# Depthwise causal convolution rewritten as a two-phase (even/odd) three-product form, with its gating, buffers and layer-norm read-out

A Trainium2 kernel in raw Bass, reviewed for correctness before it was run.

## The reference

~~~python
import jax, jax.numpy as jnp
from jax import lax
import numpy as np
D_MODEL = 1024
BATCH = 1
SEQ = 1024
DEPTH = 1
CONV_DIM = D_MODEL
CONV_KERNEL = 31
POOL_DIM = D_MODEL
POOL_WINDOWS = (2, 4, 8, 16)
N_POOL_GROUPS = len(POOL_WINDOWS)
POOL_GROUP_DIM = POOL_DIM // N_POOL_GROUPS
POOL_OUT_GROUP_DIM = D_MODEL // N_POOL_GROUPS
D_FF = 2816
FFN_KERNEL = 3
IN_COLS = 2 * CONV_DIM + POOL_DIM + 2 * D_MODEL
EPS = 1e-6
kernel_name = "hybrid_gated_conformer_pool_block"
def rmsnorm(x, g):
    xf = x.astype(jnp.float32)
    y = xf * lax.rsqrt(jnp.mean(xf * xf, axis=-1, keepdims=True) + EPS)
    return (y * g.astype(jnp.float32)).astype(x.dtype)
def layernorm(x, g, b):
    xf = x.astype(jnp.float32)
    mu = jnp.mean(xf, axis=-1, keepdims=True)
    var = jnp.mean(jnp.square(xf - mu), axis=-1, keepdims=True)
    y = (xf - mu) * lax.rsqrt(var + EPS)
    return (y * g.astype(jnp.float32) + b.astype(jnp.float32)).astype(x.dtype)
def causal_dwconv(x, w, b):
    k, c = w.shape
    xp = jnp.pad(x, ((0, 0), (k - 1, 0), (0, 0)))
    y = lax.conv_general_dilated(
        xp, w[:, None, :].astype(x.dtype), window_strides=(1,), padding="VALID",
        dimension_numbers=("NWC", "WIO", "NWC"), feature_group_count=c)
    return y + b
def conformer_conv_branch(val, gate, dw_w, dw_b, ln_g, ln_b, w_out):
    u = val * jax.nn.sigmoid(gate)
    u = causal_dwconv(u, dw_w, dw_b)
    u = layernorm(u, ln_g, ln_b)
    u = jax.nn.silu(u)
    return jnp.einsum("bsc,cd->bsd", u, w_out)
def pool_branch(u, w_groups, scale):
    b, s, _ = u.shape
    uf = u.astype(jnp.float32).reshape(b, s, N_POOL_GROUPS, POOL_GROUP_DIM)
    cs = jnp.cumsum(uf, axis=1)
    pos1 = jnp.arange(1, s + 1, dtype=jnp.float32)[None, :, None]
    outs = []
    for g, w in enumerate(POOL_WINDOWS):
        c = cs[:, :, g]
        lag = jnp.pad(c[:, : s - w], ((0, 0), (w, 0), (0, 0)))
        cnt = jnp.minimum(pos1, float(w))
        outs.append((c - lag) / cnt - uf[:, :, g])
    pooled = jnp.stack(outs, axis=2).astype(u.dtype)
    y = jnp.einsum("bsgc,gcd->bsgd", pooled, w_groups).reshape(b, s, D_MODEL)
    return y * scale
def gdfn(h, w_up, dw_w, dw_b, w_down):
    u = jnp.einsum("bsd,df->bsf", h, w_up)
    u = causal_dwconv(u, dw_w, dw_b)
    a, g = jnp.split(u, 2, axis=-1)
    return jnp.einsum("bsf,fd->bsd", jax.nn.gelu(a) * g, w_down)
def setup_inputs(seed: int = 0) -> dict:
    key = jax.random.key(seed)
    ks = jax.random.split(key, 20)
    f32 = jnp.float32
    nrm = lambda k, shape: jax.random.normal(k, shape, f32)
    L, D = DEPTH, D_MODEL
    return {
        "x": nrm(ks[0], (BATCH, SEQ, D)),
        "w_in": nrm(ks[1], (L, D, IN_COLS)) * D ** -0.5,
        "b_in": nrm(ks[2], (L, IN_COLS)) * 0.02,
        "conv_dw_w": nrm(ks[3], (L, CONV_KERNEL, CONV_DIM)) * CONV_KERNEL ** -0.5,
        "conv_dw_b": nrm(ks[4], (L, CONV_DIM)) * 0.02,
        "conv_ln_g": 1.0 + 0.05 * nrm(ks[5], (L, CONV_DIM)),
        "conv_ln_b": 0.02 * nrm(ks[6], (L, CONV_DIM)),
        "conv_w_out": nrm(ks[7], (L, CONV_DIM, D)) * CONV_DIM ** -0.5,
        "pool_w": nrm(ks[8], (L, N_POOL_GROUPS, POOL_GROUP_DIM, POOL_OUT_GROUP_DIM)) * POOL_GROUP_DIM ** -0.5,
        "pool_scale": 1.0 + 0.05 * nrm(ks[9], (L, D)),
        "mix_w_out": nrm(ks[10], (L, D, D)) * D ** -0.5,
        "norm_mix": 1.0 + 0.05 * nrm(ks[11], (L, D)),
        "ffn_w_up": nrm(ks[12], (L, D, 2 * D_FF)) * D ** -0.5,
        "ffn_dw_w": nrm(ks[13], (L, FFN_KERNEL, 2 * D_FF)) * FFN_KERNEL ** -0.5,
        "ffn_dw_b": nrm(ks[14], (L, 2 * D_FF)) * 0.02,
        "ffn_w_down": nrm(ks[15], (L, D_FF, D)) * D_FF ** -0.5,
        "norm_ffn": 1.0 + 0.05 * nrm(ks[16], (L, D)),
        "norm_final": 1.0 + 0.05 * nrm(ks[17], (D,)),
    }
def reference(x, w_in, b_in, conv_dw_w, conv_dw_b, conv_ln_g, conv_ln_b, conv_w_out,
              pool_w, pool_scale, mix_w_out, norm_mix, ffn_w_up, ffn_dw_w, ffn_dw_b,
              ffn_w_down, norm_ffn, norm_final):
    c0 = CONV_DIM
    c1 = 2 * CONV_DIM
    c2 = c1 + POOL_DIM
    c3 = c2 + D_MODEL
    for l in range(DEPTH):
        h = rmsnorm(x, norm_mix[l])
        proj = jnp.einsum("bsd,dc->bsc", h, w_in[l]) + b_in[l]
        conv_val, conv_gate = proj[..., :c0], proj[..., c0:c1]
        pool_in = proj[..., c1:c2]
        gate_a = jax.nn.sigmoid(proj[..., c2:c3])
        gate_b = jax.nn.sigmoid(proj[..., c3:])
        ya = conformer_conv_branch(conv_val, conv_gate, conv_dw_w[l], conv_dw_b[l],
                                   conv_ln_g[l], conv_ln_b[l], conv_w_out[l])
        yb = pool_branch(pool_in, pool_w[l], pool_scale[l])
        merged = gate_a * ya + gate_b * yb
        x = x + jnp.einsum("bsd,de->bse", merged, mix_w_out[l])
        h = rmsnorm(x, norm_ffn[l])
        x = x + gdfn(h, ffn_w_up[l], ffn_dw_w[l], ffn_dw_b[l], ffn_w_down[l])
    return rmsnorm(x, norm_final)
_drawn_inputs = setup_inputs
def setup_inputs(seed=0):
    import zlib
    import numpy as np
    out = dict(_drawn_inputs(seed))
    spreads = {}
    factors = {'b_in': 6.445,
     'conv_dw_b': 4.413,
     'conv_ln_g': 2.858,
     'conv_ln_b': 8.0,
     'ffn_dw_b': 4.066,
     'pool_scale': 3.492,
     'norm_ffn': 2.711}
    for name, (base, spread) in spreads.items():
        noise = np.random.default_rng([zlib.crc32(name.encode()), seed]).standard_normal(out[name].shape)
        drawn = base * np.exp(spread * noise) if base else spread * noise
        out[name] = __import__('jax').numpy.asarray(drawn.astype(out[name].dtype))
    for name, factor in factors.items():
        out[name] = (out[name] * factor).astype(out[name].dtype)
    return out
~~~

## The kernel before

This version passed the check below.

Parts that the change does not touch are left out, as marked.

~~~python
EPS = 1e-6
P = 128
SEQ = 1024
HALF = SEQ // 2
PARTS = 4
PART = SEQ // PARTS
DM = 1024
KT = DM // P
TAPS = 31
PAD = TAPS - 1
WINDOWS = (2, 4, 8, 16)
NG = len(WINDOWS)
WPAD = max(WINDOWS)
D_FF = 2816
FT = D_FF // P
CH = 8 * P
PLAIN = 2
BLOCK = 4 * HALF
_cols = {}
_n = 0
for _name, _w in (("norm_mix", KT), ("b_in", 5 * KT), ("conv_w", KT * TAPS), ("conv_b", KT), ("ln_g", KT),
                  ("ln_b", KT), ("scale", KT), ("norm_ffn", KT), ("norm_final", KT),
                  ("ffn_w", 2 * FT * 3), ("ffn_b", 2 * FT), ("edge", NG * WPAD)):
    _cols[_name] = _n
    _n += _w
NPAR = _n
START = tuple((x[0], int(x[1])) for x in (
# ... lines 28 to 32 left out
CHUNK, TURN = {}, {}
# ... lines 34 to 38 left out
N_PAIRS, T_PAIRS = CHUNK["a", PAIR0] - 2 * PAIR0, TURN["a", PAIR0] - 2 * PAIR0
N_OUT = 5 * KT
N_MIX = N_OUT + KT
N_FFN = N_MIX + 2 * KT
N_UP = 2 * PLAIN
NCHUNKS = N_FFN + N_UP
PRODUCTS = ("W11*B11", "S2*T2", "S1*T1", "S3*T3", "W12*B21", "W22*T4", "S4*B22")
NP7 = len(PRODUCTS)
P1, P6, P5, P7, P2, P4, P3 = range(NP7)
FIRST_DOWN = NP7 * (FT - PLAIN)
RING = 8
DKT = FT // 2
N_DOWN = 4 * DKT
EXTRA_AT, EXTRAS = 3 * DKT, 6
G_SLOTS = 14
def operand(p, j=0):
    return NP7 * (p - PLAIN) + j
POSTS = ("u2", "u3", "c22", "c21", "c12")
# ... lines 57 to 70 left out
BESIDE = {2: ["glu0"], 4: ["w0", "w1"], 5: ["glu1"], 8: ["lo0", "cs0"], 9: ["glu2"], 12: ["lo1", "cs1", "w2"],
# ... lines 72 to 75 left out
def build(nc, xT, wstream, wffn, pool_w, params, outT):
# ... lines 77 to 80 left out
    ACT = mybir.ActivationFunctionType
    ALU = mybir.AluOpType
    MEAN_AT = 5
    SUMMED1 = 4
    FINAL = ((0, HALF), (HALF, HALF + PART), (HALF + PART, SEQ))
    BY_POOL = 2
    ctx = ExitStack()
    with ctx:
        def sb(name, cols, dt=f32):
            return ctx.enter_context(nc.sbuf_tensor(name, [P, cols], dt))
        def two_views(name_f32, name_f32r, cols):
            with nc.sbuf_tensor(name_f32, [P, cols], f32) as plain:
                pass
            return plain, sb(name_f32r, cols, f32r)
        def sem(name):
            return ctx.enter_context(nc.semaphore(name))
        def sems(*names):
            return [sem(n) for n in names]
        TS = KT * SEQ
        h_hi, h_lo = sb("h_hi", TS, f32r), sb("h_lo", TS, f32r)
        res = sb("res", TS)
        cv, cv_r = two_views("cv", "cv_r", TS)
        ga, ga_r = two_views("ga", "ga_r", TS)
        raw = sb("raw", 2 * CH)
        w_hi, w_lo = sb("w_hi", 2 * CH, f32r), sb("w_lo", 2 * CH, f32r)
        GLW = PAD + SEQ + 2
        tmp = sb("tmp", 2 * GLW + 2 * SEQ + WPAD)
        par = sb("par", NPAR)
        ones, ident = sb("ones", P), sb("ident", P)
        eps = sb("eps", 1)
        small = sb("small", 64)
        mean_w = sb("mean_w", P)
        ps = ctx.enter_context(nc.psum_tensor("ps", [P, 4 * SEQ], f32))
        def slot(n, a=0, b=SEQ):
            return ps[:, n * SEQ + a:n * SEQ + b]
        def bank(n, a=0, b=HALF):
            return ps[:, n * HALF + a:n * HALF + b]
        def tile(t, i, a=0, b=SEQ):
            return t[:, bass.ds(i * SEQ + a, b - a)]
        def span(h):
            return h * HALF, (h + 1) * HALF
        def part(p):
            return p * PART, (p + 1) * PART
        def par1(name, i):
            return par[:, bass.ds(i + _cols[name], 1)]
        csum = tmp[:, 2 * GLW:2 * GLW + SEQ]
        sgb = tmp[:, 2 * GLW + SEQ:2 * GLW + 2 * SEQ]
        def glu(c, a, n=SEQ):
            return tmp[:, bass.ds((c % 2) * GLW + a, n)]
        sq = [tmp[:, i * GLW:i * GLW + SEQ] for i in range(2)]
        diag = tmp[:, 0:SEQ]
        def sq2(t):
            return sq[1][:, t % 2 * HALF:(t % 2 + 1) * HALF]
        def up_kept(t, s):
            return t[:, 6 * SEQ + s * CH:6 * SEQ + (s + 1) * CH]
        NORM2_AT = {KT + 1: (0, 1, 2), KT + 2: (3, 4), KT + 3: (5, 6), KT + 4: (7,)}
        raw_ffn = [tmp[:, 0:BLOCK], res[:, 0:BLOCK]]
        raw_down = [tmp[:, 0:BLOCK], raw[:, 0:BLOCK]]
        w_sum = [tmp[:, 3 * SEQ + 64 + i * HALF:3 * SEQ + 64 + (i + 1) * HALF] for i in range(2)]
        acc_a = [raw[:, 0:SEQ], tile(res, 2), tile(res, 4)]
        acc_b = [raw[:, SEQ:2 * SEQ], tile(res, 3), tile(res, 5)]
        v1 = [res[:, 6 * SEQ + i * HALF:6 * SEQ + (i + 1) * HALF] for i in range(2)]
        u2, u3 = (res[:, 7 * SEQ + i * HALF:7 * SEQ + (i + 1) * HALF] for i in range(2))
        g_in = [tmp[:, (2 + i) * SEQ:(3 + i) * SEQ] for i in range(2)]
        def four(t, i, h=None):
            if h is None:
                return t[:, i * SEQ:i * SEQ + BLOCK].rearrange("p (k n) -> p k n", k=4)
# ... lines 148 to 162 left out
        G_HOME = ("B11", "T2", "T1", "T3", "B21", "T4", "B22")
        G_FREE = (P1, P6, P5, P7, P2, P4, P3)
# ... lines 165 to 183 left out
        XW = WPAD + SEQ
# ... lines 185 to 189 left out
        GW = 4 * P
# ... lines 191 to 193 left out
        xre_loaded = sem("xre_loaded")
        x_loaded = [[sem(f"x_loaded{p}{q}") for q in range(2 if p == 0 else 1)] for p in range(PARTS)]
        raw_loaded = [sem(f"raw_loaded{s}") for s in range(2)]
        split_go, w_hi_done, w_split, w_used = sems("split_go", "w_hi_done", "w_split", "w_used")
        consts, act_go, root_ready = sems("consts", "act_go", "root_ready")
        inverted = sem("inverted")
        s1_half, s1_out, pool_mm = sems("s1_half", "s1_out", "pool_mm")
        var_done, std_done, diag_done, bc_done = sems("var_done", "std_done", "diag_done", "bc_done")
        NORM_TILES = (PARTS * (PART // P,)) + (KT, HALF // P, HALF // P, HALF // P, PART // P, PART // P)
        def norm(i, names):
            return {"nth": i + 1, "diags": sum(NORM_TILES[:i])} | {n: sem(f"norm{i}_{n}") for n in names}
        n1 = [norm(p, ("sq_a", "val", "hi", "lo_v") + extra)
              for p, extra in enumerate((("sum", "sq_v"), ("sum",)) + (PARTS - 2) * (("sum", "lo_p"),))]
        pads, sums, pw_hi_done, pw_lo_done, p_mean, p_hi, p_lo = sems(
            "pads", "sums", "pw_hi_done", "pw_lo_done", "p_mean", "p_hi", "p_lo")
        val_out, glu_done, conv_tap, conv_last, cv_done, cs_done, gb_done = sems(
            "val_out", "glu_done", "conv_tap", "conv_last", "cv_done", "cs_done", "gb_done")
        ln = norm(PARTS, ("mean", "d", "sq", "sum", "n", "z"))
        h_used, z_hi, z_lo = sems("h_used", "z_hi", "z_lo")
        co_a, co_m, co_hi, co_lo = sems("co_a", "co_m", "co_hi", "co_lo")
        x1_done = sem("x1_done")
        n2_sq, n2_sum = sems("n2_sq", "n2_sum")
        n2 = [norm(PARTS + 1 + h, ("val", "hi", "lo_v", "lo_p")) for h in range(2)]
        x1_loaded = sem("x1_kept_most")
        x1_back = [sem(f"x1_back{i}") for i in range(2)]
        x1_last = sem("x1_kept_last")
        t_sum, t_hi, t_lo = sems("t_sum", "t_hi", "t_lo")
        f_raw = [sem(f"f_raw{i}") for i in range(2)]
        f_sum, f_whi, f_wlo, f_used = sems("f_sum", "f_whi", "f_wlo", "f_used")
        f_v1, f_post = sems("f_v1", "f_post")
        f_acca, f_accb, f_ca1, f_ca, f_cb1, f_cb, f_gelu, f_g = sems(
# ... lines 225 to 231 left out
        x1_kept = nc.dram_tensor("x1_kept", (KT * P, SEQ), f32, kind="Internal").ap()
        g_dram = nc.dram_tensor("g_kept", (FT * P, SEQ), f32, kind="Internal").ap()
        block = ctx.enter_context(nc.Block())
        def wait(eng, s, v):
            if not (isinstance(v, int) and v <= 0):
                eng.wait_ge(s, v)
        def out_of(turn):
            return 2 * turn + 2
        @block.sync
        def _(sp):
# ... lines 242 to 249 left out
            load_x(0)
            sp.dma_start(par[:, 0:KT], params[:, 0:KT]).then_inc(gain_loaded, 16)
            load_weights(0)
            load_x(1)
            load_weights(1)
            load_x(2)
            load_x(3)
            sp.dma_start(par[:, KT:], params[:, KT:]).then_inc(par_loaded, 16)
            with sp.Fori(1, NCHUNKS // 2) as i:
                for s in range(2):
                    sp.wait_ge(w_split, 2 * i + s - 1)
                    sp.dma_start(raw[:, s * CH:(s + 1) * CH],
                                 wstream[bass.ds((2 * i + s) * P, P), :]).then_inc(raw_loaded[s], 16)
            o_d = outT.rearrange("(k p) n -> p k n", p=P)
            def ffn_weights(b, dst, n):
                sp.wait_ge(f_wlo, n)
                sp.dma_start(dst, wffn[b * P:(b + 1) * P, :]).then_inc(f_raw[b % 2], 16)
            def keep_g(p):
                sp.wait_ge(f_g, p + 1)
                sp.dma_start(g_dram[p * P:(p + 1) * P, :], acc_b[p % 3]).then_inc(g_kept[p % 3], 16)
            def load_g(f):
                sp.wait_ge(g_kept[f % 3], 16 * (f // 3 + 1))
# ... lines 272 to 325 left out
        def _(pool):
# ... lines 327 to 331 left out
            pool.affine_select(out=ident[:, :], in_=ident[:, :], compare_op=ALU.not_equal, fill=1.0,
                               base=0, pattern=[[-1, P]], channel_multiplier=1).then_inc(consts, 1)
            def split(n, s, i):
                pool.wait_ge(raw_loaded[s], 16 * (i + 1))
                wait(pool, w_used, n - 1)
                pool.sem_inc(split_go, 1)
                r, hi, lo = (t[:, s * CH:(s + 1) * CH] for t in (raw, w_hi, w_lo))
                pool.tensor_scalar(hi, r, 1.0, 0.0, ALU.mult, ALU.add).then_inc(w_hi_done, 1)
                pool.wait_ge(w_hi_done, n + 1)
                pool.tensor_tensor(lo, r, hi.bitcast(f32), ALU.subtract).then_inc(w_split, 1)
            def beside(what, i):
                if what == "glu":
                    pool.wait_ge(val_out, i + 1)
                    pool.wait_ge(s1_out, out_of(TURN["g", i]))
                    if i == 0:
                        pool.wait_ge(pads, 3)
                    pool.tensor_tensor(glu(i, PAD), glu(i, PAD), tile(cv, i), ALU.mult).then_inc(glu_done, 1)
                if what == "cs":
                    pool.wait_ge(cv_done, i + 1)
                    wait(pool, cs_done, i)
                    pool.tensor_tensor(csum, csum, tile(cv, i), ALU.add).then_inc(cs_done, 1)
                if what == "gb":
                    pool.wait_ge(s1_out, out_of(TURN["b", i]))
                    pool.tensor_tensor(tile(res, i), sgb, tile(res, i), ALU.mult).then_inc(gb_done, 1)
                if what == "lo":
                    wait(pool, pool_mm, 2 * i)
                    for j in range(2):
                        pool.wait_ge(p_hi, 2 * i + j + 1)
                        pool.tensor_tensor(pp_lo[j], px[j][:, WPAD:], pp_hi[j].bitcast(f32), ALU.subtract).then_inc(p_lo, 1)
                if what == "w":
                    pool.wait_ge(pw_loaded, 16)
                    wait(pool, pool_mm, 2 * (i - 1))
                    r = pw_raw[:, i * GW:(i + 1) * GW]
                    pool.tensor_scalar(pw_hi[i % 2], r, 1.0, 0.0, ALU.mult, ALU.add).then_inc(pw_hi_done, 1)
                    pool.wait_ge(pw_hi_done, i + 1)
                    pool.tensor_tensor(pw_lo[i % 2], r, pw_hi[i % 2].bitcast(f32), ALU.subtract).then_inc(pw_lo_done, 1)
            LOOSE = max(BESIDE) // 2 + 1
            for n in range(2):
                split(n, n, 0)
            def low_halves(z, a, b, bufs, ks=range(1, KT, 2)):
                for k in ks:
                    pool.wait_ge(z["hi"], k + 1)
                    val = bufs[k % 4] if bufs else tile(res, k, a, b)
                    pool.tensor_tensor(tile(h_lo, k, a, b), val, tile(h_hi, k, a, b).bitcast(f32),
                                       ALU.subtract).then_inc(z["lo_p"], 1)
            for p in range(1, PARTS):
                z, squares = n1[p], n1_sq[p % 2]
                for k in range(SUMMED1 if p == 1 else 1, KT):
                    pool.wait_ge(z["sq_a"], k + 1)
                    wait(pool, z["sum"], k - 1)
                    pool.tensor_tensor(squares[0], squares[0], squares[k], ALU.add).then_inc(z["sum"], 1)
            for p in range(2, PARTS):
                low_halves(n1[p], *part(p), n1_nt[p % 2])
# ... lines 385 to 392 left out
            FIRST_LOW = N_MIX + 12
# ... lines 394 to 399 left out
            for n in range(N_FFN + 2, NCHUNKS):
                s = n % 2
                pool.wait_ge(raw_loaded[s], 16 * (n // 2 + 1))
                pool.wait_ge(w_used, N_FFN)
                hi, lo = up_kept(cv_r, s), up_kept(ga_r, s)
                pool.tensor_scalar(hi, raw[:, s * CH:(s + 1) * CH], 1.0, 0.0, ALU.mult, ALU.add).then_inc(w_hi_done, 1)
                pool.wait_ge(w_hi_done, n + 1)
                pool.tensor_tensor(lo, raw[:, s * CH:(s + 1) * CH], hi.bitcast(f32), ALU.subtract).then_inc(w_split, 1)
            low_halves(n2[1], *span(1), None)
            def w_low(n, src):
                pool.wait_ge(f_whi, n + 1)
                hi = ring_part(w_hi, h_hi, cv_r, ring_slot(n))
                lo = ring_part(w_lo, h_lo, ga_r, ring_slot(n))
                pool.tensor_tensor(lo, src, hi.bitcast(f32), ALU.subtract).then_inc(f_wlo, 1)
            def quarter(t, i):
                return t[:, i * HALF:(i + 1) * HALF]
            for p in range(PLAIN, FT):
# ... lines 417 to 425 left out
                pool.wait_ge(f_sum, done + 1)
                pool.tensor_tensor(w_sum[1], w_sum[0], w11, ALU.add).then_inc(f_sum, 1)
                pool.tensor_tensor(w21, w11, w21, ALU.add).then_inc(f_sum, 1)
                w_low(n + P1, w11)
                pool.wait_ge(f_sum, done + 2)
# ... lines 431 to 435 left out
                pool.wait_ge(f_wlo, n + P2 + 1)
                pool.tensor_tensor(w12, w_sum[1], w12, ALU.add).then_inc(f_sum, 1)
                w_low(n + P4, w22)
                pool.wait_ge(f_sum, done + 4)
# ... lines 440 to 447 left out
            for j in range(BY_POOL):
                pool.tensor_scalar(last[j], last[j], par1("norm_final", KT - BY_POOL + j), None, ALU.mult).then_inc(last_gain, 1)
            pool.wait_ge(last_scale, 1)
            for j in range(BY_POOL):
                pool.wait_ge(last_gain, j + 1)
                pool.tensor_tensor(last[j], last[j], nf_scale, ALU.mult).then_inc(last_out, 1)
        @block.scalar
        def _(act):
            def deviation(z, std, var, n=HALF // P):
                act.wait_ge(var_done, z["nth"])
                act.activation(small[:, std:std + n], var[:, 0:n], ACT.Sqrt, bias=eps[:, :]).then_inc(std_done, 1)
            def root_table():
                act.activation(small[:, 63:64], eps[:, :], ACT.Sqrt).then_inc(root_ready, 1)
# ... lines 461 to 470 left out
            for p in range(PARTS):
                for k in range(KT):
                    act.wait_ge(n1[p]["val"], k + 1)
                    act.activation(tile(h_hi, k, *part(p)), n1_nt[p % 2][k % 4], ACT.Copy).then_inc(n1[p]["hi"], 1)
                    if p + 1 < PARTS and k == (KT - 1 if p == 0 else 3):
                        deviation(n1[p + 1], 4 * (p + 1), bank(6 + (p + 1) % 2), PART // P)
# ... lines 477 to 481 left out
            def hold(i):
                if not isinstance(i, int):
                    act.sem_inc(act_go, 1)
            act.wait_ge(n1[-1]["lo_v"], KT // 2)
            act.wait_ge(n1[-1]["lo_p"], KT // 2)
            act.wait_ge(par_loaded, 16)
            act.dma_start(pw_raw, pool_w).then_inc(pw_loaded, 16)
            def read_out(turn, second, second_val, out_ap, func, **kw):
                for h in range(2):
                    act.wait_ge(*((s1_half, turn + 1) if h == 0 else (second, second_val)))
                    hold(turn)
                    act.activation(out_ap[:, h * HALF:(h + 1) * HALF], slot(1, *span(h)), func, **kw).then_inc(s1_out, 1)
            def value(c, n):
                act.wait_ge(w_used, n + 1)
                if c == 0:
                    act.wait_ge(pads, 3)
                wait(act, cv_done, c - 1)
                act.activation(glu(c, PAD), slot(0), ACT.Identity, bias=par1("b_in", c)).then_inc(val_out, 1)
            def gate(c, turn, n):
                if c == 6:
                    act.wait_ge(p_lo, 2 * NG)
                read_out(turn, w_used, n + 1, tile(cv, c), ACT.Sigmoid, bias=par1("b_in", KT + c))
            def gate_a(c, turn, n):
                read_out(turn, w_used, n + 1, tile(ga, c), ACT.Sigmoid, bias=par1("b_in", 3 * KT + c))
            def gate_b(c, turn, n):
                wait(act, gb_done, c)
                if isinstance(c, int) and c == 0:
                    act.wait_ge(p_mean, 2 * NG)
                read_out(turn, w_used, n + 1, sgb, ACT.Sigmoid, bias=par1("b_in", 4 * KT + c))
            def pool_in(t, turn, n):
                wait(act, p_lo, 2 * (t // 2))
                read_out(turn, w_used, n + 1, px[t % 2][:, WPAD:], ACT.Identity, bias=par1("b_in", 2 * KT + t))
            def pool_hi(g):
                for j in range(2):
                    act.wait_ge(p_mean, 2 * g + j + 1)
                    wait(act, pool_mm, 2 * g)
                    act.activation(pp_hi[j], px[j][:, WPAD:], ACT.Copy).then_inc(p_hi, 1)
            def pool_out(g, turn):
                for m in range(2):
                    read_out(turn + m, pool_mm, 2 * g + m + 1, tile(res, 2 * g + m), ACT.Copy, scale=par1("scale", 2 * g + m))
# ... lines 522 to 537 left out
            def ln_squares(c0, c1):
                for c in range(c0, c1):
                    act.wait_ge(ln["d"], c + 1)
                    wait(act, ln["sum"], c - 1)
                    act.activation(sq[c % 2], tile(cv, c), ACT.Square).then_inc(ln["sq"], 1)
            ln_squares(0, 4)
            gate_a(MEAN_AT, 2 * MEAN_AT + T_PAIRS, 2 * MEAN_AT + N_PAIRS)
            ln_squares(4, KT)
            gate_b(MEAN_AT, 2 * MEAN_AT + T_PAIRS + 1, 2 * MEAN_AT + N_PAIRS + 1)
            deviation(ln, 16, slot(3), KT)
            def ln_silu(c0, c1):
                for c in range(c0, c1):
                    act.wait_ge(ln["n"], c + 1)
                    act.activation(tile(cv, c), tile(cv, c), ACT.Silu, bias=par1("ln_b", c), scale=par1("ln_g", c)).then_inc(ln["z"], 1)
            gate_a(MEAN_AT + 1, 2 * (MEAN_AT + 1) + T_PAIRS, 2 * (MEAN_AT + 1) + N_PAIRS)
            ln_silu(0, 3)
            gate_b(MEAN_AT + 1, 2 * (MEAN_AT + 1) + T_PAIRS + 1, 2 * (MEAN_AT + 1) + N_PAIRS + 1)
            ln_silu(3, 6)
            ln_silu(6, KT)
            act.wait_ge(w_used, N_OUT - 1)
            act.activation(tile(ga, KT - 1), slot(0), ACT.Sigmoid, bias=par1("b_in", 4 * KT - 1)).then_inc(s1_out, 2)
            for c in range(KT):
                act.wait_ge(*((h_used, c + 1) if c < KT - 1 else (w_used, N_OUT)))
                act.wait_ge(ln["z"], c + 1)
                act.activation(tile(h_hi, c), tile(cv, c), ACT.Copy).then_inc(z_hi, 1)
            act.wait_ge(gb_done, KT - 1)
            act.activation(sgb, slot(1), ACT.Sigmoid, bias=par1("b_in", 5 * KT - 1)).then_inc(s1_out, 2)
            act.wait_ge(z_lo, KT)
            xr = xT.rearrange("(k p) n -> p k n", p=P)
            with act.Fori(0, KT // 2) as i:
                for j in range(2):
                    act.wait_ge(co_m, 2 * i + j + 1)
                    act.activation(tile(cv_r, 2 * i + j), tile(res, 2 * i + j), ACT.Copy).then_inc(co_hi, 1)
                act.wait_ge(co_lo, 2 * i + 2)
                act.dma_start(res[:, bass.ds(2 * i * SEQ, 2 * SEQ)].rearrange("p (k n) -> p k n", k=2),
                              xr[:, bass.ds(2 * i, 2), :]).then_inc(xre_loaded, 16)
            act.wait_ge(root_ready, 1)
            root_table()
            kept = x1_kept.rearrange("(k p) n -> p k n", p=P)
            def x1_square(t):
                h, m = divmod(t, KT)
                half = tile(res, m, *span(h))
                act.wait_ge(x1_done, t + 1)
                wait(act, n2_sum, t - 1)
                act.activation(sq2(t), half, ACT.Square).then_inc(n2_sq, 1)
                act.dma_start(kept[:, m, h * HALF:(h + 1) * HALF], half).then_inc(x1_last if h else x1_loaded, 16)
            def norm2_high(h, k):
                act.wait_ge(n2[h]["val"], k + 1)
                act.activation(tile(h_hi, k, *span(h)), tile(res, k, *span(h)), ACT.Copy).then_inc(n2[h]["hi"], 1)
            for t in range(KT + 1):
                x1_square(t)
# ... lines 589 to 596 left out
            def t_high(name, n_sum, src):
                act.wait_ge(t_sum, n_sum)
                if name == "T4":
                    act.wait_ge(w_used, N_FFN + 2)
                at = int(name[1]) - 1
                act.activation(four(cv_r, 2 * at), src, ACT.Copy).then_inc(t_hi, 1)
            def first_a(p, need):
                act.wait_ge(*need)
                if p >= 3:
                    act.wait_ge(f_g, p - 2)
                act.activation(acc_a[p % 3], slot(2 * (p % 2)), ACT.Identity, bias=par1("ffn_b", p),
                               scale=par1("ffn_w", p * 3 + 2)).then_inc(f_acca, 1)
            def first_b(p, need):
                act.wait_ge(*need)
                if p >= 3:
                    act.wait_ge(g_kept[p % 3], 16 * (p // 3))
                act.activation(acc_b[p % 3], slot(2 * (p % 2) + 1), ACT.Identity, bias=par1("ffn_b", p + FT),
                               scale=par1("ffn_w", (p + FT) * 3 + 2)).then_inc(f_accb, 1)
            def gelu(p):
                act.wait_ge(f_ca, p + 1)
                act.activation(acc_a[p % 3], acc_a[p % 3], ACT.Gelu_apprx_tanh).then_inc(f_gelu, 1)
            def w_high(n, src):
                if n < 2:
                    act.wait_ge(w_used, NCHUNKS - 1)
                elif n < RING:
                    act.wait_ge(w_used, NCHUNKS)
                else:
                    act.wait_ge(f_used, before_in_ring(n))
                act.activation(ring_part(w_hi, h_hi, cv_r, ring_slot(n)), src, ACT.Copy).then_inc(f_whi, 1)
            def pair_high(p, j):
                w, done = raw_ffn[p % 2], 4 * (p - PLAIN)
# ... lines 628 to 630 left out
                if sums:
                    act.wait_ge(f_sum, done + sums)
                w_high(operand(p, j), w_sum[j == P6] if at is None else w[:, at * HALF:(at + 1) * HALF])
            def down_high(d):
# ... lines 635 to 730 left out
        def _(dve):
            n_inverted = [0]
            def invert(z, std, dst, n=HALF // P):
# ... lines 734 to 737 left out
                for j in range(n):
                    dve.tensor_scalar(dst[:, j * P:(j + 1) * P], ident[:, :], small[:, std + n + j:std + n + j + 1], None,
                                      ALU.mult).then_inc(diag_done, 1)
            def normed(z, a, b, gain, scales, bufs, shared, at=None, between=None):
                dve.wait_ge(bc_done, z["nth"])
                def val(k):
                    return bufs[k % 4] if bufs else tile(res, k, a, b)
                def low(k):
# ... lines 746 to 748 left out
                    dve.tensor_tensor(tile(h_lo, k, a, b), val(k), tile(h_hi, k, a, b).bitcast(f32),
                                      ALU.subtract).then_inc(z["lo_v"], 1)
                for k in range(KT):
                    if k >= 4 and bufs:
# ... lines 753 to 756 left out
                    dve.scalar_tensor_tensor(out=val(k), in0=tile(res, k, a, b), scalar=par1(gain, k),
                                             in1=scales, op0=ALU.mult, op1=ALU.mult).then_inc(z["val"], 1)
                    if k:
                        low(k - 1)
# ... lines 761 to 768 left out
            for q in range(2):
                for k in range(4 * q + 1, 4 * q + 4, 2):
                    dve.wait_ge(x_loaded[0][q], 16)
                    dve.tensor_tensor(n1_sq[0][k], tile(res, k, *part(0)), tile(res, k, *part(0)), ALU.mult).then_inc(n1[0]["sq_v"], 1)
                a = 4 * q * PART
                for n in (2, 1):
# ... lines 775 to 779 left out
                    dve.tensor_tensor(tmp[:, a:a + n * PART], tmp[:, a:a + n * PART], tmp[:, a + n * PART:a + 2 * n * PART],
                                      ALU.add).then_inc(n1[0]["sum"], 1)
            dve.wait_ge(n1[0]["sum"], 4)
            dve.tensor_tensor(n1_sq[0][0], n1_sq[0][0], n1_sq[0][4], ALU.add).then_inc(n1[0]["sum"], 1)
            dve.wait_ge(gain_loaded, 16)
            def invert1(p):
                invert(n1[p], 4 * p, n1_diag[p], PART // P)
            invert1(0)
            for k in range(1, SUMMED1):
                dve.wait_ge(n1[1]["sq_a"], k + 1)
                wait(dve, n1[1]["sum"], k - 1)
                dve.tensor_tensor(n1_sq[1][0], n1_sq[1][0], n1_sq[1][k], ALU.add).then_inc(n1[1]["sum"], 1)
            for p in range(PARTS):
                if p >= 2:
                    settled(n1[p - 2], False)
                normed(n1[p], *part(p), "norm_mix", bank(4 + p % 2, 0, PART), n1_nt[p % 2], p >= 2,
                       None if p + 1 == PARTS else 7 if p == 0 else 4, lambda: invert1(p + 1))
            for z in n1[2:]:
                settled(z, True)
            dve.wait_ge(par_loaded, 16)
            for c in range(2):
                dve.memset(glu(c, 0, PAD), 0.0).then_inc(pads, 1)
            dve.memset(csum, 0.0).then_inc(pads, 1)
            for t in px + pst:
                dve.memset(t[:, 0:WPAD], 0.0).then_inc(pads, 1)
            dve.wait_ge(pads, 7)
            def conv(c, between=(), at=None):
                base = c * (TAPS - 1)
                dve.wait_ge(glu_done, c + 1)
                order = [PAD, PAD - 1] + list(range(PAD - 1))
                for n, t in enumerate(order):
                    if n == at:
                        between()
                    acc, w = slot(2 + n % 2), par1("conv_w", c * TAPS + t)
                    if n == 0:
                        wait(dve, cv_done, c)
                        dve.tensor_scalar(acc, glu(c, t), w, par1("conv_b", c), ALU.mult, ALU.add).then_inc(conv_tap, 1)
                    elif n == 1:
                        dve.tensor_scalar(acc, glu(c, t), w, None, ALU.mult).then_inc(conv_tap, 1)
                    else:
                        dve.wait_ge(conv_tap, base + n - 1)
                        last = n == TAPS - 1
                        dve.scalar_tensor_tensor(out=tile(cv, c) if last else acc, in0=glu(c, t), scalar=w, in1=acc,
                                                 op0=ALU.mult, op1=ALU.add).then_inc(conv_last if last else conv_tap, 1)
                dve.wait_ge(conv_last, c + 1)
                dve.tensor_tensor(tile(cv, c), slot(3), tile(cv, c), ALU.add).then_inc(cv_done, 1)
            n_sums = [0]
            def added(ins):
                n_sums[0] += 1
                ins.then_inc(sums, 1)
                dve.wait_ge(sums, n_sums[0])
            def pool_mean(g):
                w = WINDOWS[g]
                for j in range(2):
                    dve.wait_ge(s1_out, out_of(TURN["p", 2 * g + j]))
                    src, d, n = px[j], 1, 0
                    while d < w:
                        added(dve.tensor_tensor(pst[n][:, WPAD:], src[:, WPAD:], src[:, WPAD - d:WPAD - d + SEQ], ALU.add))
                        src, d, n = pst[n], 2 * d, 1 - n
                    e = _cols["edge"] + g * WPAD
                    added(dve.tensor_tensor(src[:, WPAD:2 * WPAD], src[:, WPAD:2 * WPAD], par[:, e:e + WPAD], ALU.mult))
                    dve.scalar_tensor_tensor(out=px[j][:, WPAD:], in0=src[:, WPAD:], scalar=1.0 / w, in1=px[j][:, WPAD:],
                                             op0=ALU.mult, op1=ALU.subtract).then_inc(p_mean, 1)
                    dve.wait_ge(p_mean, 2 * g + j + 1)
            conv(0)
# ... lines 845 to 850 left out
            dve.wait_ge(cs_done, KT - 1)
            dve.wait_ge(cv_done, KT)
            dve.tensor_tensor(csum, csum, tile(cv, KT - 1), ALU.add).then_inc(cs_done, 1)
            dve.wait_ge(ln["mean"], 2)
            def centre(c):
                dve.tensor_tensor(tile(cv, c), tile(cv, c), slot(2), ALU.subtract).then_inc(ln["d"], 1)
            def add_square(squared, summed, k):
                dve.wait_ge(squared, k + 1)
                wait(dve, summed, k)
                if k == 0:
                    dve.tensor_copy(csum, sq[0]).then_inc(summed, 1)
                else:
                    dve.tensor_tensor(csum, csum, sq[k % 2], ALU.add).then_inc(summed, 1)
            for c in range(KT):
                centre(c)
                if c:
                    add_square(ln["sq"], ln["sum"], c - 1)
            add_square(ln["sq"], ln["sum"], KT - 1)
            invert(ln, 16, diag, KT)
            dve.wait_ge(bc_done, ln["nth"])
            for c in range(KT):
                dve.tensor_tensor(tile(cv, c), tile(cv, c), slot(2), ALU.mult).then_inc(ln["n"], 1)
            for c in range(KT):
                dve.wait_ge(z_hi, c + 1)
                dve.tensor_tensor(tile(h_lo, c), tile(cv, c), tile(h_hi, c).bitcast(f32), ALU.subtract).then_inc(z_lo, 1)
            dve.wait_ge(s1_out, out_of(TURN["a", KT - 1]))
            dve.wait_ge(gb_done, KT)
            with dve.Fori(0, KT // 2) as i:
                for j in range(2):
                    m = 2 * i + j
                    dve.wait_ge(w_used, N_OUT + m + 1)
                    dve.tensor_tensor(tile(ga, m), slot(j), tile(ga, m), ALU.mult).then_inc(co_a, 1)
                    dve.wait_ge(co_a, m + 1)
                    dve.tensor_tensor(tile(res, m), tile(ga, m), tile(res, m), ALU.add).then_inc(co_m, 1)
                    dve.wait_ge(co_hi, m + 1)
                    dve.tensor_tensor(tile(ga_r, m), tile(res, m), tile(cv_r, m).bitcast(f32), ALU.subtract).then_inc(co_lo, 1)
            dve.wait_ge(xre_loaded, 16 * (KT // 2))
            def x1_add(t):
                h, m = divmod(t, KT)
                half = tile(res, m, *span(h))
                dve.wait_ge(w_used, N_MIX + t + 1)
                dve.tensor_tensor(half, bank(t % 4), half, ALU.add).then_inc(x1_done, 1)
            def add_square2(t):
                h, m = divmod(t, KT)
# ... lines 895 to 898 left out
                else:
                    dve.wait_ge(n2_sum, t)
                    dve.tensor_tensor(csum[:, a:b], csum[:, a:b], sq2(t), ALU.add).then_inc(n2_sum, 1)
            def norm2(h, k):
                z, half = n2[h], tile(res, k, *span(h))
# ... lines 904 to 906 left out
                dve.scalar_tensor_tensor(out=half, in0=half, scalar=par1("norm_ffn", k), in1=slot(2, *span(h)),
                                         op0=ALU.mult, op1=ALU.mult).then_inc(z["val"], 1)
                if k % 2:
                    dve.wait_ge(z["hi"], k)
                    dve.tensor_tensor(tile(h_lo, k - 1, *span(h)), tile(res, k - 1, *span(h)),
                                      tile(h_hi, k - 1, *span(h)).bitcast(f32), ALU.subtract).then_inc(z["lo_v"], 1)
            for t in range(KT):
                x1_add(t)
# ... lines 915 to 930 left out
            b11, b12, b21, b22 = four(res, 0, 0), four(res, 0, 1), four(res, 4, 0), four(res, 4, 1)
            dve.tensor_tensor(b11, b11, b12, ALU.subtract).then_inc(t_sum, 1)
            dve.tensor_tensor(b12, b12, b22, ALU.subtract).then_inc(t_sum, 1)
            dve.wait_ge(t_sum, 1)
            dve.tensor_tensor(b22, b11, b22, ALU.add).then_inc(t_sum, 1)
            dve.wait_ge(t_sum, 3)
            dve.tensor_tensor(b21, b21, b22, ALU.subtract).then_inc(t_sum, 1)
            def t_low(name, n, src):
                dve.wait_ge(t_hi, n)
                at = 2 * (int(name[1]) - 1)
                dve.tensor_tensor(four(ga_r, at), src, four(cv_r, at).bitcast(f32), ALU.subtract).then_inc(t_lo, 1)
            def taps(p, f, acc, started, first_tap, done, s):
                dve.wait_ge(started, p + 1)
                for d, s_done in ((1, first_tap), (2, done)):
# ... lines 945 to 1401 left out
def kernel(**inputs):
# ... lines 1403 to 1408 left out
    args = [nc.dram_tensor(f"in_{n}", arrays[n].shape, mybir.dt.float32, kind="ExternalInput").ap()
            for n in ("xT", "wstream", "wffn", "pool_w", "params")]
    out = nc.dram_tensor("outT", (DM, SEQ), mybir.dt.float32, kind="ExternalOutput").ap()
# ... lines 1412 to 1415 left out
~~~

## The change

The 31-tap causal convolution on the vector engine is split into even and odd samples. Three half-length sums replace the full-length taps: the even taps on even samples, the odd taps on odd samples, and the summed taps on the sum of both phases. That gives 47 passes of 512 columns per channel tile instead of 31 passes of 1024. The value and gate read-outs write the phases apart, the layer norm runs in phase order, and the copy into `h_hi`/`h_lo` restores time order.

~~~diff
--- before.py
+++ after.py
@@ -6,9 +6,10 @@
 PART = SEQ // PARTS
 DM = 1024
 KT = DM // P
 TAPS = 31
-PAD = TAPS - 1
+PHASE = (TAPS + 1) // 2
+PAD = PHASE - 1
 WINDOWS = (2, 4, 8, 16)
 NG = len(WINDOWS)
 WPAD = max(WINDOWS)
 D_FF = 2816
@@ -102,11 +103,12 @@
         cv, cv_r = two_views("cv", "cv_r", TS)
         ga, ga_r = two_views("ga", "ga_r", TS)
         raw = sb("raw", 2 * CH)
         w_hi, w_lo = sb("w_hi", 2 * CH, f32r), sb("w_lo", 2 * CH, f32r)
-        GLW = PAD + SEQ + 2
+        GLW = 2 * (PAD + HALF)
         tmp = sb("tmp", 2 * GLW + 2 * SEQ + WPAD)
         par = sb("par", NPAR)
+        both_w = sb("both_w", KT * PHASE)
         ones, ident = sb("ones", P), sb("ident", P)
         eps = sb("eps", 1)
         small = sb("small", 64)
         mean_w = sb("mean_w", P)
@@ -124,10 +126,20 @@
         def par1(name, i):
             return par[:, bass.ds(i + _cols[name], 1)]
         csum = tmp[:, 2 * GLW:2 * GLW + SEQ]
         sgb = tmp[:, 2 * GLW + SEQ:2 * GLW + 2 * SEQ]
-        def glu(c, a, n=SEQ):
-            return tmp[:, bass.ds((c % 2) * GLW + a, n)]
+        def apart(t):
+            return t.rearrange("p (m t) -> p t m", t=2)
+        def planes(t):
+            return t.rearrange("p (t m) -> p t m", t=2)
+        def together(t):
+            return t.rearrange("p (t m) -> p m t", t=2)
+        def glu(c, odd, delay=0):
+            return tmp[:, bass.ds((c % 2) * GLW + odd * (PAD + HALF) + PAD - delay, HALF)]
+        def glu_planes(c):
+            return planes(tmp[:, bass.ds((c % 2) * GLW, GLW)])[:, :, PAD:]
+        def glu_both(c, delay=0):
+            return cv[:, bass.ds(c * SEQ + PAD - delay, HALF)]
         sq = [tmp[:, i * GLW:i * GLW + SEQ] for i in range(2)]
         diag = tmp[:, 0:SEQ]
         def sq2(t):
             return sq[1][:, t % 2 * HALF:(t % 2 + 1) * HALF]
@@ -205,8 +217,9 @@
         n1 = [norm(p, ("sq_a", "val", "hi", "lo_v") + extra)
               for p, extra in enumerate((("sum", "sq_v"), ("sum",)) + (PARTS - 2) * (("sum", "lo_p"),))]
         pads, sums, pw_hi_done, pw_lo_done, p_mean, p_hi, p_lo = sems(
             "pads", "sums", "pw_hi_done", "pw_lo_done", "p_mean", "p_hi", "p_lo")
+        gated = sem("gated")
         val_out, glu_done, conv_tap, conv_last, cv_done, cs_done, gb_done = sems(
             "val_out", "glu_done", "conv_tap", "conv_last", "cv_done", "cs_done", "gb_done")
         ln = norm(PARTS, ("mean", "d", "sq", "sum", "n", "z"))
         h_used, z_hi, z_lo = sems("h_used", "z_hi", "z_lo")
@@ -343,10 +356,13 @@
                 if what == "glu":
                     pool.wait_ge(val_out, i + 1)
                     pool.wait_ge(s1_out, out_of(TURN["g", i]))
                     if i == 0:
-                        pool.wait_ge(pads, 3)
-                    pool.tensor_tensor(glu(i, PAD), glu(i, PAD), tile(cv, i), ALU.mult).then_inc(glu_done, 1)
+                            pool.wait_ge(pads, 5)
+                    pool.tensor_tensor(glu_planes(i), glu_planes(i), planes(tile(cv, i)), ALU.mult).then_inc(gated, 1)
+                    pool.wait_ge(gated, i + 1)
+                    pool.memset(cv[:, i * SEQ:i * SEQ + PAD], 0.0).then_inc(glu_done, 1)
+                    pool.tensor_tensor(glu_both(i), glu(i, 0), glu(i, 1), ALU.add).then_inc(glu_done, 1)
                 if what == "cs":
                     pool.wait_ge(cv_done, i + 1)
                     wait(pool, cs_done, i)
                     pool.tensor_tensor(csum, csum, tile(cv, i), ALU.add).then_inc(cs_done, 1)
@@ -493,15 +509,18 @@
                     act.activation(out_ap[:, h * HALF:(h + 1) * HALF], slot(1, *span(h)), func, **kw).then_inc(s1_out, 1)
             def value(c, n):
                 act.wait_ge(w_used, n + 1)
                 if c == 0:
-                    act.wait_ge(pads, 3)
+                    act.wait_ge(pads, 5)
                 wait(act, cv_done, c - 1)
-                act.activation(glu(c, PAD), slot(0), ACT.Identity, bias=par1("b_in", c)).then_inc(val_out, 1)
+                act.activation(glu_planes(c), apart(slot(0)), ACT.Identity, bias=par1("b_in", c)).then_inc(val_out, 1)
             def gate(c, turn, n):
                 if c == 6:
                     act.wait_ge(p_lo, 2 * NG)
-                read_out(turn, w_used, n + 1, tile(cv, c), ACT.Sigmoid, bias=par1("b_in", KT + c))
+                for h in range(2):
+                    act.wait_ge(*((s1_half, turn + 1) if h == 0 else (w_used, n + 1)))
+                    act.activation(planes(tile(cv, c))[:, :, h * PART:(h + 1) * PART], apart(slot(1, *span(h))),
+                                   ACT.Sigmoid, bias=par1("b_in", KT + c)).then_inc(s1_out, 1)
             def gate_a(c, turn, n):
                 read_out(turn, w_used, n + 1, tile(ga, c), ACT.Sigmoid, bias=par1("b_in", 3 * KT + c))
             def gate_b(c, turn, n):
                 wait(act, gb_done, c)
@@ -558,9 +577,9 @@
             act.activation(tile(ga, KT - 1), slot(0), ACT.Sigmoid, bias=par1("b_in", 4 * KT - 1)).then_inc(s1_out, 2)
             for c in range(KT):
                 act.wait_ge(*((h_used, c + 1) if c < KT - 1 else (w_used, N_OUT)))
                 act.wait_ge(ln["z"], c + 1)
-                act.activation(tile(h_hi, c), tile(cv, c), ACT.Copy).then_inc(z_hi, 1)
+                act.activation(tile(h_hi, c), together(tile(cv, c)), ACT.Copy).then_inc(z_hi, 1)
             act.wait_ge(gb_done, KT - 1)
             act.activation(sgb, slot(1), ACT.Sigmoid, bias=par1("b_in", 5 * KT - 1)).then_inc(s1_out, 2)
             act.wait_ge(z_lo, KT)
             xr = xT.rearrange("(k p) n -> p k n", p=P)
@@ -797,33 +816,51 @@
             for z in n1[2:]:
                 settled(z, True)
             dve.wait_ge(par_loaded, 16)
             for c in range(2):
-                dve.memset(glu(c, 0, PAD), 0.0).then_inc(pads, 1)
+                for odd in range(2):
+                    a = c * GLW + odd * (PAD + HALF)
+                    dve.memset(tmp[:, a:a + PAD], 0.0).then_inc(pads, 1)
             dve.memset(csum, 0.0).then_inc(pads, 1)
             for t in px + pst:
                 dve.memset(t[:, 0:WPAD], 0.0).then_inc(pads, 1)
-            dve.wait_ge(pads, 7)
+            taps_w = par[:, _cols["conv_w"]:_cols["conv_w"] + KT * TAPS].rearrange("p (c t) -> p c t", c=KT)
+            both = both_w[:, :].rearrange("p (c t) -> p c t", c=KT)
+            dve.tensor_copy(both[:, :, 0:1], taps_w[:, :, 0:1]).then_inc(pads, 1)
+            dve.tensor_tensor(both[:, :, 1:], taps_w[:, :, 1::2], taps_w[:, :, 2::2], ALU.add).then_inc(pads, 1)
+            dve.wait_ge(pads, 11)
             def conv(c, between=(), at=None):
-                base = c * (TAPS - 1)
-                dve.wait_ge(glu_done, c + 1)
-                order = [PAD, PAD - 1] + list(range(PAD - 1))
-                for n, t in enumerate(order):
-                    if n == at:
+                base = c * (3 * PHASE - 1)
+                dve.wait_ge(glu_done, 2 * c + 2)
+                wait(dve, cv_done, c)
+                acc_b, acc_e, acc_o = bank(4), bank(5), bank(6)
+                n = 0
+                for u in range(PHASE):
+                    if u == at:
                         between()
-                    acc, w = slot(2 + n % 2), par1("conv_w", c * TAPS + t)
-                    if n == 0:
-                        wait(dve, cv_done, c)
-                        dve.tensor_scalar(acc, glu(c, t), w, par1("conv_b", c), ALU.mult, ALU.add).then_inc(conv_tap, 1)
-                    elif n == 1:
-                        dve.tensor_scalar(acc, glu(c, t), w, None, ALU.mult).then_inc(conv_tap, 1)
-                    else:
-                        dve.wait_ge(conv_tap, base + n - 1)
-                        last = n == TAPS - 1
-                        dve.scalar_tensor_tensor(out=tile(cv, c) if last else acc, in0=glu(c, t), scalar=w, in1=acc,
-                                                 op0=ALU.mult, op1=ALU.add).then_inc(conv_last if last else conv_tap, 1)
-                dve.wait_ge(conv_last, c + 1)
-                dve.tensor_tensor(tile(cv, c), slot(3), tile(cv, c), ALU.add).then_inc(cv_done, 1)
+                    back = PHASE - 1 - u
+                    sums = [(acc_b, glu_both(c, back), both_w[:, bass.ds(c * PHASE + u, 1)]),
+                            (acc_e, glu(c, 0, back), par1("conv_w", c * TAPS + 2 * u))]
+                    if back:
+                        sums.append((acc_o, glu(c, 1, back - 1), par1("conv_w", c * TAPS + 2 * u + 1)))
+                    for acc, x, w in sums:
+                        if u == 0:
+                            dve.tensor_scalar(acc, x, w, None, ALU.mult).then_inc(conv_tap, 1)
+                        else:
+                            dve.wait_ge(conv_tap, base + n - 2)
+                            out = x if acc is acc_o and back == 1 else acc
+                            dve.scalar_tensor_tensor(out=out, in0=x, scalar=w, in1=acc, op0=ALU.mult,
+                                                     op1=ALU.add).then_inc(conv_tap, 1)
+                        n += 1
+                even, odd = (cv[:, bass.ds(c * SEQ + i * HALF, HALF)] for i in range(2))
+                bias = par1("conv_b", c)
+                dve.wait_ge(conv_tap, base + n)
+                dve.tensor_tensor(odd, acc_b, glu(c, 1), ALU.subtract).then_inc(conv_last, 1)
+                dve.scalar_tensor_tensor(out=even, in0=glu(c, 1, 1), scalar=bias, in1=acc_e, op0=ALU.add,
+                                         op1=ALU.add).then_inc(conv_last, 1)
+                dve.wait_ge(conv_last, 2 * c + 2)
+                dve.scalar_tensor_tensor(out=odd, in0=odd, scalar=bias, in1=acc_e, op0=ALU.add,
+                                         op1=ALU.subtract).then_inc(cv_done, 1)
             n_sums = [0]
             def added(ins):
                 n_sums[0] += 1
                 ins.then_inc(sums, 1)
@@ -871,9 +908,9 @@
             for c in range(KT):
                 dve.tensor_tensor(tile(cv, c), tile(cv, c), slot(2), ALU.mult).then_inc(ln["n"], 1)
             for c in range(KT):
                 dve.wait_ge(z_hi, c + 1)
-                dve.tensor_tensor(tile(h_lo, c), tile(cv, c), tile(h_hi, c).bitcast(f32), ALU.subtract).then_inc(z_lo, 1)
+                dve.tensor_tensor(tile(h_lo, c), together(tile(cv, c)), tile(h_hi, c).bitcast(f32), ALU.subtract).then_inc(z_lo, 1)
             dve.wait_ge(s1_out, out_of(TURN["a", KT - 1]))
             dve.wait_ge(gb_done, KT)
             with dve.Fori(0, KT // 2) as i:
                 for j in range(2):
~~~

## The check

The check is the build for the chip, then a run in the instruction-level simulator with its race detector on. The run must end, and the outputs must be finite and agree with the reference within bounds. The ways it can end:

A. it passes
B. a data race: two accesses to the same memory (SBUF, PSUM or DRAM) that nothing orders, a PSUM bank conflict among them
C. a semaphore race: a wait that different increments can meet, or an increment or clear that is not ordered with a wait and can change what the wait sees
D. deadlock or hang: instructions wait on each other for ever, whether the build finds the cycle, the simulator stops, or the run times out
E. NaN or inf turns up in an output or on the way
F. wrong values: finite, but they differ from the reference by more than the check allows
G. a read of memory that was never written or still holds another tile's data, or an access out of bounds
H. the build refuses the kernel: no space, an operand or instruction that the hardware rules do not allow, or a check of the builder such as low-precision accumulation
I. the chip stops the program with an error

## The review, before the run

**Algebra.** Tap t has lag 30 − t. Even taps 2u act at phase lag `back = 15 - u`, and odd taps 2u+1 act at `back - 1`. With E and O the even-tap and odd-tap filters, y_even = E·x_e + delay(O·x_o). Also y_odd = (E+O)(x_e+x_o) − E·x_e − O·x_o.
- The summed filter at u must be w[2u] + w[2u−1]. `taps_w[:, :, 1::2]` and `[:, :, 2::2]` have 15 entries each, filling `both[:, :, 1:]`, and `both[0]` is w[0]. Correct.
- The last odd pass (u = 14) writes into `glu(c, 1)`, so `glu(c, 1, 1)` is the delayed sum, with the zero pad at index PAD−1 as its first element. No later pass reads the odd samples.
- The ends give `acc_e + delayed + bias` and `acc_b - O + bias - acc_e`. Both match.

**conv_tap counts.** There are 16·3 − 1 = 47 passes, and `base = c * (3 * PHASE - 1)`. Pass n needs pass n−3, and `wait_ge(conv_tap, base + n - 2)` says exactly that. At u = 15, passes 45 and 46 need 42 and 43 and wait for 43 and 44. The in-place write at n = 44 waits for 42, so pass 41, the last shifted reader of that row, is complete. The tail waits for all 47.

**cv tile reuse.** The gate fills both planes. Pool multiplies, waits `gated`, then clears 15 columns and writes the phase sum at columns 15 to 526. Both writes increment `glu_done`, and conv waits for 2c+2. The results overwrite the phase sum only after all taps finish. `conv_last` 2c+2 orders the final read of `odd`, and `cv_done` follows it.

**glu double buffer.** Each plane is 527 columns, and two planes make GLW = 1054. `value(c)` still waits for `cv_done` c−1, which covers the last glu reads two tiles back. Pads are never overwritten while the convolutions run.

**pads.** 4 + 1 + 4 + 2 = 11, matching `wait_ge(pads, 11)`. The value and glu waits of 5 cover the four pads and `csum`.

**PSUM.** Banks 4, 5 and 6 lie inside the slots 2 and 3 that the old conv owned. Each vector instruction has one PSUM tensor input, within the Trainium skill's "PSUM — Partial Sum Buffer" limit. The next conv waits for `cv_done` before restarting the accumulators.

**Space.** `tmp` shrinks to 4172 columns. `w_sum` ends at 4160 and `csum` at 3132, below `w_sum`'s start at 3136. `both_w` adds 512 bytes per partition. The visible tensors total about 205 KiB of the roughly 208 KiB usable that the skill's "SBUF — State Buffer" page gives.

**Order of positions.** Mean, variance and scale work per column, so phase order is consistent through the layer norm. `together` restores time order for both halves of the operand. The gate halves map to plane columns h·256 onwards, as they should.

**gate without hold.** `hold` acts only on non-integer turns. `gate` tests `c == 6`, so gate turns look static and nothing is lost.

**Numerics.** The subtraction costs a few fp32 roundings, which is harmless.

**Doubtful places.**
- `act.activation(tile(h_hi, c), together(tile(cv, c)), ACT.Copy)` and the matching `h_lo` subtraction pair a [128, 1024] operand with a [128, 512, 2] one. Element counts and order agree. Elsewhere the code takes care to give operands equal shapes (`four`, `planes`). A builder that compares shapes would refuse this; one that counts elements accepts it. This deserves the least trust.
- `at` used to index 31 taps and now indexes 16 steps. The `conv(c, ..., at)` calls are in the omitted lines. An `at` above 15 would skip `pool_mean`, and the waits on `p_mean` would hang. The Pool order (`lo0` before `glu2`) wants the mean early in the conv, so a small `at` is likelier.

The synchronisation and arithmetic close; the two open points depend on code not shown.

A 63%, B 3%, C 2%, D 9%, E 1%, F 4%, G 2%, H 15%, I 1%.

Forecast: A

## The result

The version passed the check. It also gave the right result on a Trainium2 chip.

## Which parts matter

Each of these was run through the same check:

- the change without its part at lines 209 to 348 (from `val_out, glu_done, conv_tap, conv_last, cv_done, cs_done, gb_done = se`) of the kernel before: was refused by the build ("IndexError: For AP AP { tensor: Py(0x7fdf72c1f1a0), offset: Int(0), ap: BoxedI64Pairs([[4172, 128], [1, 4172]]), const_val: None, runtime_checks: RuntimeChecks(None), dep_tracking_offset: None }, index DynSlice(start=7920, size=512, step=1), with start_max=7920, for dimension 1 is out of range [0, 4172). This range may be overly conservative - you can refine it with nc.s_assert_within/ge/le() /   line 337, in build: @block.gpsimd /   line 400, in _: beside(x[:-1], int(x[-1]))")
- the change without its part at lines 497 to 503 (from `act.wait_ge(pads, 3)`) of the kernel before: was refused by the build ("IndexError: For AP AP { tensor: Py(0x7fb2b0e17240), offset: Int(0), ap: BoxedI64Pairs([[4172, 128], [1, 4172]]), const_val: None, runtime_checks: RuntimeChecks(None), dep_tracking_offset: None }, index DynSlice(start=7920, size=512, step=1), with start_max=7920, for dimension 1 is out of range [0, 4172). This range may be overly conservative - you can refine it with nc.s_assert_within/ge/le() /   line 470, in build: @block.scalar /   line 544, in _: value(i, CHUNK[kind, i])")
- the change without its part at lines 805 to 875 (from `dve.wait_ge(pads, 7)`) of the kernel before: was refused by the build ("IndexError: For AP AP { tensor: Py(0x7f975743b100), offset: Int(0), ap: BoxedI64Pairs([[4172, 128], [1, 4172]]), const_val: None, runtime_checks: RuntimeChecks(None), dep_tracking_offset: None }, index DynSlice(start=7920, size=512, step=1), with start_max=7920, for dimension 1 is out of range [0, 4172). This range may be overly conservative - you can refine it with nc.s_assert_within/ge/le() /   line 749, in build: @block.vector /   line 865, in _: conv(0)")

## Why

**Operand addresses.** Each of the three left-out runs kept a call of the old form, `glu(c, PAD)`, `glu(i, PAD)` or `glu(c, t)` with t = PAD. The new `glu(c, odd, delay=0)` reads that 15 as a plane number. The start is 15·(15 + 512) + 15 = 7920, past the 4172 columns of `tmp`, which is the index in all three messages. These runs prove that the call sites must move together. They were refused at build, so they test neither ordering nor arithmetic.

**Gating on Pool.** The multiply reads the gate from `tile(cv, i)` and writes `glu_planes(i)`. The `memset` then clears 15 columns of that gate tile and the phase sum reads both planes. `pool.wait_ge(gated, i + 1)` stands between. Both later writes raise `glu_done`, and `dve.wait_ge(glu_done, 2 * c + 2)` asks for both. Had the old `c + 1` stayed, the first convolution could start after one of the two (not run).

**Accumulators.** The passes rotate over banks 4, 5 and 6, 47 per tile, and pass n builds on pass n−3. `dve.wait_ge(conv_tap, base + n - 2)` makes passes 0 to n−3 complete. It still holds at u = 15, where the odd pass drops out: passes 45 and 46 need 42 and 43 and wait for 43 and 44 completions or more. One less than n−2 would leave the rotation unordered (not run). The Trainium skill's page "VectorE: DVE Perf Modes" says that the drain between vector instructions does not make a same-engine read-after-write safe. The stale reads it reports were between consecutive instructions, and one instruction in between removed them; here two stand between, so the page does not show that a missing wait would give wrong values on a chip.

**The in-place odd sum.** `out = x if acc is acc_o and back == 1 else acc` puts the finished odd sum over the odd samples at pass 44. Its wait covers pass 41, the last shifted reader of that plane. The move does two jobs. The zero column before the plane supplies the first element of `glu(c, 1, 1)`. Each closing instruction then has one PSUM input, either `acc_b` or `acc_e`. With the odd sum left in a bank, the `even` line would have taken two PSUM tensors; the skill's "PSUM — Partial Sum Buffer" says the second is then read as zeros (not run).

**Output over input.** The phase sum sits at columns 15 to 526 of the tile; `even` covers 0 to 511 and `odd` 512 to 1023. Both overlap it, so both writes must wait for pass 45, its last reader. `dve.wait_ge(conv_tap, base + n)` with n = 47 covers that pass, and also pass 46, whose `acc_e` the `even` line reads. `conv_last` at 2c + 2 orders the final update of `odd`.

**A shadowed name.** Inside `conv`, `sums` is now a list, while `added` raises a semaphore of that name. `added` is defined outside `conv`, so it still sees the semaphore if it is reached through `between()`; the calls that pass `between` are in omitted lines.

**Counts and layout.** The old `pads` wait of 7 was 2 + 1 + 4. The new one is 4 + 1 + 4 + 2 = 11. Mean, variance and scale act per column, so phase order is harmless until `together(tile(cv, c))` restores time order in both `h_hi` and `h_lo`.

**Not settled.** The pass shows that the builder accepts a [128, 1024] output with a [128, 512, 2] input, and that no wait starves, so the omitted `at` values were usable. The error margin left by the subtraction form is not shown. No run leaves out `together`, `both_w` or the new waits alone.

## On a chip

The result states that this version also gave the right values on a Trainium2 chip, so correctness there was observed. The skill's vector page warns of stale same-engine reads on silicon where no semaphore stands; in the convolution code the `conv_tap` and `conv_last` waits cover those places. Nothing shown gives the speed or how results vary over repeated chip runs.

## The review in hindsight

The forecast was right. What decided it was working the three-product form down to its ends (u = 0, 14 and 15) and checking `conv_tap` there, where the rotation of three becomes two: "passes 45 and 46 need 42 and 43 and wait for 43 and 44". Deriving `pads` as 11 and checking the single PSUM input of each closing instruction closed two more places.

The place given least trust, the unequal operand shapes around `together`, was accepted by the build. The code shown could not settle that, and the `at` doubt rested on omitted lines.

One small gap remains. The review did not mention that `sums` inside `conv` hides the semaphore of the same name that `added` raises. Python's scoping makes it safe, but it needed a line. Two right statements could have been fuller. The review said that the results overwrite the phase sum only after all taps finish, but did not give the column ranges of the results; and it said that each vector instruction has one PSUM input, but not that the in-place odd sum is what keeps `even` at one.

## What to carry to other kernels

When a helper changes what its arguments mean, find every call: here each stale call turned 15 into a plane number and the build refused address 7920. When a loop rotates accumulators, check the wait at the trip where the rotation changes length as well as in the steady state. Where results overwrite an operand, compare column ranges and require a wait for all passes that read it. Count PSUM inputs in the closing instructions, since the skill says a second one is read as zeros without an error.
